# A change to a kernel

A Trainium2 kernel in raw Bass. Each change is traced through the code before it is run; then its result is given, and at the end why.

## The inputs

From the reference program:

~~~python
D_MODEL = 1024
BATCH = 1
SEQ = 256
DEPTH = 1
N_META = 16
D_MIX = D_MODEL
D_HYENA = D_MIX // 2
D_HGRN = D_MIX - D_HYENA
HYENA_ORDER = 2
SHORT_CONV = 3
FILTER_EMB = 33
FILTER_BANDS = (FILTER_EMB - 1) // 2
FILTER_HIDDEN = 64
DECAY_TARGET = 1e-2
FAST_DECAY_PCT = 0.3
SLOW_DECAY_PCT = 1.5
HGRN_HEAD_DIM = 128
HGRN_HEADS = D_HGRN // HGRN_HEAD_DIM
CHUNK = 64
N_GROUPS = 8
EXPERTS_PER_GROUP = 8
N_EXPERTS = N_GROUPS * EXPERTS_PER_GROUP
TOP_K = 2
D_EXPERT = D_MODEL // 2
MOE_BLOCK = 128
D_HYENA_PROJ = (HYENA_ORDER + 1) * D_HYENA
D_HGRN_PROJ = 5 * D_HGRN
D_IN_PROJ = D_HYENA_PROJ + D_HGRN_PROJ
EPS = 1e-6
DEPTH_2 = 2
N_MEM = 256
N_BRANCH = 5
BRANCH_WIDTH = D_MODEL // 2
N_HEADS = 4
HEAD_DIM = BRANCH_WIDTH // N_HEADS
SB_BLOCK = 128
GMLP_BLOCK = 128
GM_GROUPS = 4
CONV_WIDTH = 4
ROPE_BASE = 10000.0
_first_inputs = second_inputs
_narrow_inputs = second_inputs
_drawn_inputs = setup_inputs
def setup_inputs(seed=0):
    out = dict(first_inputs(seed))
    for name, value in second_inputs(seed + 1).items():
        if name != "x":
            out[name + "_2"] = value
    return out
def setup_inputs(seed=0):
    import zlib
    import numpy as np
    out = dict(_drawn_inputs(seed))
    spreads = {}
    factors = {'lb_bwd': 4.615,
     'b_fgate_2': 26.088,
     'hgrn_norm': 3.975,
     'filt_freq': 3.375,
     'hyena_norm': 2.772,
     'norm_ffn': 3.011}
    for name, (base, spread) in spreads.items():
        noise = np.random.default_rng([zlib.crc32(name.encode()), seed]).standard_normal(out[name].shape)
        drawn = base * np.exp(spread * noise) if base else spread * noise
        out[name] = jnp.asarray(drawn.astype(out[name].dtype))
    for name, factor in factors.items():
        out[name] = (out[name] * factor).astype(out[name].dtype)
    return out
~~~

## The kernel

This version passes the check below. Parts that the changes do not touch are left out, as marked.

~~~python
import math
from contextlib import ExitStack
import numpy as np
import concourse.bass as bass
from concourse import mybir
F32 = mybir.dt.float32
I32 = mybir.dt.int32
ALU = mybir.AluOpType
ACT = mybir.ActivationFunctionType
AX = mybir.AxisListType.X
P = 128
D = 1024
# ... lines 13 to 47 left out
WSLOT = 4096
# ... lines 49 to 51 left out
RING = 6
# ... lines 53 to 67 left out
ON_TOKENS = ("sb_v", "ml_v", "rt_v", "gm_v")
# ... lines 69 to 73 left out
U_BANK = (1, 4, 5)
# ... lines 75 to 77 left out
        self.parts, self.at, self.n = [], {}, 0
# ... lines 79 to 82 left out
        self.at[name] = (self.n, a.shape[1])
# ... lines 84 to 123 left out
    for at, kt, qs in ((0, 0, np.arange(SEQ)), (SEQ, 1, np.arange(P, SEQ))):
# ... lines 125 to 197 left out
        self.eng, self.sem, self.base, self.n = eng, sem, 0, 0
# ... lines 199 to 209 left out
    def __init__(self, arena, at=0):
        self.arena, self.at = arena, at
# ... lines 212 to 220 left out
def norm_squares(act, src, squares, done):
    act.activation(squares, src, ACT.Square).then_inc(done, 1)
# ... lines 223 to 229 left out
def build_program(nc, d, spot):
    with ExitStack() as ctx:
        named = {}
        def sem(name):
            if name not in named:
                named[name] = nc.alloc_semaphore(name)
            return named[name]
        ring = ctx.enter_context(nc.sbuf_tensor("ring", [P, RING, WSLOT], F32))
        arena = ctx.enter_context(nc.sbuf_tensor("arena", [P, SHARED_W], F32))
        early = ctx.enter_context(nc.sbuf_tensor("early", [P, WSLOT], F32))
# ... lines 240 to 269 left out
        scratch = ring[:, RING - 2:RING, :].rearrange("p a b -> p (a b)")
# ... lines 271 to 274 left out
        assert m2.at <= 2 * WSLOT
# ... lines 276 to 325 left out
        ly.at = kept_at
        rt_q, rt_k = ly.take(4, SEQ), ly.take(4, SEQ)
        rt_qk = arena[:, kept_at:kept_at + 8 * SEQ]
        ly.at = kept_at + 2 * KD * SEQ
# ... lines 330 to 339 left out
        kept.at = kv_at
# ... lines 341 to 354 left out
        spare = ring[:, RING2:RING, :].rearrange("p a b -> p (a b)")
# ... lines 356 to 380 left out
        assert lw.at <= (RING - RING2) * WSLOT
# ... lines 382 to 386 left out
        lw = Layout(spare, 2 * WSLOT)
        post_sq = lw.take(KD, SEQ)
        merged = lw.take(2, D)
        assert lw.at <= (RING - RING2) * WSLOT
# ... lines 391 to 423 left out
        def unit_slot(u):
            key = unit_key[u]
            return ring[:, SLOT2[key], :] if key < RING2 else ring[:, key, :] if key < RING - 1 else early[:, :]
# ... lines 427 to 430 left out
        def gate_blocks(plan, b):
            lo, hi = (unit_slot(plan.merge_unit + 3 * b + i).rearrange("p (k n) -> p k n", n=D) for i in range(2))
            return lo[:, :, 0:HALF], lo[:, :, HALF:D], hi[:, :, 0:HALF], hi[:, :, HALF:D]
# ... lines 434 to 783 left out
        def layers_act(act):
# ... lines 785 to 787 left out
            for plan in plans:
# ... lines 789 to 791 left out
                def take(name, i, dst, scale=None):
                    j = job(name, i)
                    job_done(act, j)
                    src = ps[:, j % 2, :] if name in ON_TOKENS else ps[:, j % 2, 0:SEQ]
                    if name == "sb_v":
                        scale = pre_col[:, i:i + 1]
                    ins = act.copy(dst, src) if scale is None else act.mul(dst, src, scale)
# ... lines 799 to 991 left out
        def layers_dve(dve):
            vc = Chain(dve, sem("dve_layer_chain"))
            link, tick = vc.link, vc.tick
            for plan in plans:
# ... lines 996 to 1167 left out
                def head_scale(src, tag, y, done):
                    w(f"{tag}_r", 1, 1)
                    link(dve.tensor_tensor(xr(src), xr(src), xr(hn_r), ALU.mult))
                    dve.tensor_tensor(xr(y), xr(y), xr(src), ALU.mult).then_inc(sem(done), 1)
# ... lines 1172 to 1236 left out
                def gather(b, i, out, g, u):
                    w("gate_r", Q, 4 * b + i + 1)
                    if i == 2:
                        w("up_prod", G, 7 * b + 6)
                        src, tile = ps[:, U_BANK[0], :], g
                    else:
                        w("up_q", U, 3 * b + (1, 2, 0, 3)[i])
                        src, tile = u, u
                    if b == 0:
                        dve.tensor_tensor(out, src, g, ALU.mult).then_inc(sem("merged"), 1)
# ... lines 1247 to 1250 left out
                    ins = dve.tensor_tensor(tile, src, g, ALU.mult)
# ... lines 1252 to 1339 left out
        m5 = Layout(ring[:, RING - 3, :])
# ... lines 1341 to 1345 left out
        assert m5.at <= WSLOT
        head_sq, hyena_sq = (spectra[:, i, 0:2, :].rearrange("p a b -> p (a b)").rearrange("p (a b) -> p a b", b=SEQ) for i in range(2))
        def strip_of(n):
            return 4 * UNIT_ORDER[n // 4] + n % 4
        def late_evacuated(eng, n):
            eng.wait_ge(sem("late_out"), n - WOVEN + 1 if n < WOVEN + 4 else 4 + 2 * (n - WOVEN - 3))
        e1 = Layout(arena, free_at)
        xn = e1.take(2, D)
        e1.take(2, NG + NE)
        pick = e1.take(2, NE)
        slot_of = e1.take(2, NE)
        chosen = e1.take(2, NE)
        small = e1.take(24, 16)
        onehot = e1.take(2, P)
        weighted = e1.take(2, P)
        xg = e1.take(KD, P)
        back = e1.take(SEQ)
        gate_e = e1.take(FE)
        mid = e1.take(FE)
        mid_t = e1.take(FE // P, P)
        y_slot = e1.take(D)
        spot_at = free_at + EXPERT_W - FE * 3 - D
        spot_w = arena[:, spot_at:spot_at + WSLOT]
        assert spot_at + WSLOT <= kept_at + 6 * SEQ
        router = Layout(arena, free_at).take(KD, NG + NE)
        assert free_at + KD * (NG + NE) <= forward_end
        tok_col = rstd[:, SEQ:SEQ + 2]
        assert e1.at == free_at + EXPERT_W, e1.at - free_at
        mem_w = [arena[:, at:at + WSLOT] for at in (kept_end, SHARED_W - WSLOT)]
        assert kept_end + WSLOT <= spectra_end - 4 * HALF
        mem_first = spectra[:, 2, :, :].rearrange("p a b -> p (a b)").rearrange("p (a b) -> p a b", b=SEQ)
        mem_sq = [spectra[:, i, 2:4, :].rearrange("p a b -> p (a b)").rearrange("p (a b) -> p a b", b=SEQ) for i in range(2)]
        out_sq = xr(conv[:, 4:HY, :])[:, 0:KD * SEQ].rearrange("p (a b) -> p a b", b=SEQ)
        x_tok = h[:, :, META:T]
        an = a[:, :, 0:SEQ]
        block_one = ExitStack()
        block = block_one.enter_context(nc.Block())
        m6 = Layout(ring[:, RING - 3, :])
        gained = m6.take(KD, T)
        ones_early = m6.take(P)
        eps_early = m6.take(1)
        sum_sq = m6.take(T)
        def job_evacuated(eng, j):
            eng.wait_ge(sem(f"strip_out{j % 2}"), j // 2 + 1)
        def strip_at(j):
            return ps[:, j % 2, 0:T]
        def spectrum_bank(o, i):
            return 2 + (5 * o + i) % 6
        @block.sync
        def _(sp):
            sp.dma_start(xr(h[:, 0:4, :]), d["h"][:, 0:4 * T]).then_inc(sem("in_h0"), 16)
            sp.dma_start(param1, d["param1"]).then_inc(sem("in_param1"), 16)
            first = ring[:, SLOT1[0], :].rearrange("p (s n) -> p s n", s=4)
            for i in range(4):
                sp.dma_start(first[:, i, :], d["w_first"][UNIT_ORDER[0]][:, i * KD * P:(i + 1) * KD * P]).then_inc(sem(f"w1_raw{i}"), 16)
                if i == 0:
                    sp.dma_start(xr(h[:, 4:KD, :]), d["h"][:, 4 * T:KD * T]).then_inc(sem("in_h1"), 16)
                    sp.dma_start(feat[0:33, 0:TZ], d["features"][0:33, 0:TZ]).then_inc(sem("in_feat"), 16)
                    sp.dma_start(fw1[0:33, :], d["filt_w1"]).then_inc(sem("in_feat"), 16)
                    sp.dma_start(fw2[0:64, :], d["filt_w2"]).then_inc(sem("in_feat"), 16)
            for u, unit in enumerate(UNIT_ORDER):
                if u == 0:
                    sp.dma_start(fw3[0:64, :, :], d["filt_w3"].rearrange("k (a b) -> k a b", b=HALF)).then_inc(sem("in_w3"), 16)
                    sp.dma_start(xr(window), d["features"][:, TZ:TZ + 3 * HALF]).then_inc(sem("in_w3"), 16)
                    continue
                if u >= 3:
                    sp.wait_ge(sem("strip"), 4 * (u - 2))
                sp.dma_start(ring[:, SLOT1[u % 3], :], d["w_first"][unit]).then_inc(sem(f"w1_in{u % 3}"), 16)
                if u == 2:
                    sp.dma_start(early[:, :], d["w_experts"][5][:, WSLOT:2 * WSLOT]).then_inc(sem("early_in"), 16)
                if u == 1:
                    sp.dma_start(const, d["const"]).then_inc(sem("in_const"), 16)
                    sp.dma_start(pos_i[:, :], d["positions"].partition_broadcast(P)).then_inc(sem("in_pos"), 16)
                    for l in range(LAYERS):
                        sp.dma_start(param2[:, l * w_param2:(l + 1) * w_param2], d["param2"][l]).then_inc(sem("in_param2"), 16)
                    sp.dma_start(four, d["fourier"]).then_inc(sem("in_four"), 16)
            def expert_pair(v, g, free):
                s = (v + 2) % RING
                sp.wait_ge(sem("unit_free"), free + v + 2)
                src = d["w_experts"][bass.ds(g * 6 + v // 2, 1), :, :].rearrange("a p n -> (a p) n")
                sp.dma_start(ring[:, s:s + 2, :].rearrange("p a n -> p (a n)"), src).then_inc(sem(f"w2_in{s}"), 16)
# ... lines 1427 to 1434 stand in the diff
                s = FIRST_SLOT[v]
                sp.dma_start(ring[:, s, :], unit_rows(v)).then_inc(sem(f"w2_in{s}"), 16)
            sp.wait_ge(sem("z"), 12)
            first_unit(2)
            sp.wait_ge(sem("strip"), STRIPS)
            first_unit(0)
            sp.wait_ge(sem("gate"), NH)
            first_unit(4)
            sp.wait_ge(sem("scan_ps"), 2 * NH)
            first_unit(1)
            sp.wait_ge(sem("mixed_hy"), 4)
            sp.wait_ge(sem("mixed_hg"), NH)
            sp.wait_ge(sem("rstd_mem"), 1)
            sp.dma_start(mem_w[0], d["w_mem"][0]).then_inc(sem("in_mem_w"), 16)
            sp.wait_ge(sem("strip"), STRIPS + 4)
            first_unit(5)
            sp.wait_ge(sem("strip"), STRIPS + KD)
            first_unit(6)
            sp.wait_ge(sem("ss_ffn"), 1)
            sp.dma_start(spot_w, unit_rows(3)).then_inc(sem("spot_in"), 16)
            sp.wait_ge(sem("mem_t0"), KD)
            sp.wait_ge(sem("mem_t1"), KD)
            sp.dma_start(mem_w[1], d["w_mem"][1]).then_inc(sem("in_mem_w"), 16)
            for v, used in ((7, 0), (8, 1), (9, 2), (10, 4)):
                sp.wait_ge(sem("unit_free"), 6 + used + 1)
                first_unit(v)
            for g in range(1, NH + 2):
                for v in range(0, 10, 2):
                    expert_pair(v, g, g * 12 + (g == 1 and v < 4))
                for v in (10, 11):
                    expert_last(v, g, g * 12)
                if g == NH - 1:
                    sp.wait_ge(sem("mem_ps"), NH)
                    sp.dma_start(mem_w[0], d["w_mem"][2]).then_inc(sem("in_mem_w"), 16)
                if g == NH + 1:
                    sp.wait_ge(sem("mem_ps"), NH + 2)
                    sp.dma_start(mem_w[1], d["w_mem"][3]).then_inc(sem("in_mem_w"), 16)
            sp.wait_ge(sem("rounds"), 1)
            n_rounds = sp.value_load(rounds[0:1, 0:1], min_val=1, max_val=SEQ // CAP)
            with sp.Fori(NH + 2, n_rounds * NGRP) as it:
                g = sp.snap(it % NGRP)
                for v in range(0, 10, 2):
                    expert_pair(v, g, it * 12)
                for v in (10, 11):
                    expert_last(v, g, it * 12)
            for u in range(RING2):
                sp.wait_ge(sem("unit_free"), n_rounds * (NGRP * 12) + (SLOT2[u] - 2) % RING + 1)
                layer_unit(sp, u)
        @block.tensor
        def _(pe):
            def weights(n):
                if n < RAW:
                    pe.wait_ge(sem(f"w1_raw{n}"), 16)
                elif n % 4 == 0:
                    pe.wait_ge(sem(f"w1_in{n // 4 % 3}"), 16 * (n // 12 + (n // 4 % 3 > 0)))
                return ring[:, SLOT1[n // 4 % 3], :].rearrange("p (s k m) -> p s k m", s=4, k=KD)[:, n % 4]
            def strip(n):
                w = weights(n)
                if n < WOVEN:
                    if n >= 2:
                        job_evacuated(pe, n - 2)
                    out = strip_at(n)
                else:
                    if n > WOVEN:
                        late_evacuated(pe, n - 1)
                    out = ps[:, 3, 0:T]
                for k in range(KD):
                    if n == 0:
                        pe.wait_ge(sem("gained_mix"), k + 1)
                    last = pe.matmul(out, w[:, k, :], (gained if n < RAW else a)[:, k, :], start=(k == 0), stop=(k == KD - 1))
                last.then_inc(sem("strip"), 1)
            strip(0)
            pe.wait_ge(sem("in_feat"), 48)
            pe.matmul(ps[0:64, 2, 0:TZ], fw1[0:33, :], zT[0:33, :], start=True, stop=True).then_inc(sem("hid"), 1)
            pe.wait_ge(sem("sq_mix"), 1)
            pe.matmul(ps[:, 3, 0:T], ones_early, sum_sq, start=True, stop=True).then_inc(sem("ss_mix"), 1)
            strip(1)
            strip(2)
            pe.wait_ge(sem("hid_act"), 1)
            pe.matmul(ps[0:64, 2, 0:TZ], fw2[0:64, :], hid[0:64, :], start=True, stop=True).then_inc(sem("hid"), 1)
# ... lines 1515 to 1662 left out
                    for k in range(KD):
                        last = pe.matmul(ps[:, 7, 0:SEQ], ones, mem_sq[k // 4][:, k % 4, :], start=(k == 0), stop=(k == KD - 1))
                    last.then_inc(sem("ss_mem"), 1)
                pe.wait_ge(sem("scores"), it + 1)
                pe.wait_ge(sem("state"), it + 1)
                if hd >= 1 and not bwd:
                    pe.wait_ge(sem("head"), hd)
                for c in range(NCH):
                    last = pe.matmul(ps[:, out, c * CHH:(c + 1) * CHH], vt[c][0:CHH, hd * P:(hd + 1) * P],
                                     sc_m[0:CHH, b, c * CHH:(c + 1) * CHH], start=(c == 0 and not bwd), stop=False, skip_group_check=True)
                    if c != (NCH - 1 if bwd else 0):
                        i = c if bwd else c - 1
                        last = pe.matmul(ps[:, out, c * CHH:(c + 1) * CHH], states[:, b, i * P:(i + 1) * P],
                                         f_q[:, b, c * CHH:(c + 1) * CHH], start=False, stop=False, skip_group_check=True)
                last.then_inc(sem("scan_ps"), 1)
                if it == 5:
                    pe.wait_ge(sem("z"), 10)
                    head_sum(0)
                    head_sum(1)
            w_out = [weights(STRIPS + n) for n in range(KD)]
            pe.wait_ge(sem("mixed_hy"), 4)
            pe.wait_ge(sem("mixed_hg"), NH - 1)
            for n in range(4):
                for k in range(KD - 1):
                    pe.matmul(ps[:, 4 + n // 2, n % 2 * SEQ:(n % 2 + 1) * SEQ], w_out[n][:, k, :], mixed(k),
                              start=(k == 0 and n % 2 == 0), stop=False, skip_group_check=True)
                if n == 0:
                    head_sum(NH - 1)
            pe.wait_ge(sem("mixed_hg"), NH)
            pe.sem_inc(sem("unit_free"), 4)
            for n in range(4):
                pe.matmul(ps[:, 4 + n // 2, n % 2 * SEQ:(n % 2 + 1) * SEQ], w_out[n][:, KD - 1, :], mixed(KD - 1),
                          start=False, stop=(n % 2 == 1), skip_group_check=True).then_inc(sem("strip"), 1)
            def route(c):
                pe.wait_ge(sem("gained"), c + 1)
                for tt in range(2):
                    last = pe.matmul(ps[:, 2, tt * (NG + NE):(tt + 1) * (NG + NE)], an[:, c, tt * P:(tt + 1) * P], router[:, c, :],
                                     start=(c == 0 and tt == 0), stop=(c == KD - 1), skip_group_check=True)
                if c == KD - 1:
                    last.then_inc(sem("logits_ps"), 1)
                for tt in range(2):
                    last = pe.transpose(ps[:, (3, 6, 4, 5)[c // 4 * 2 + tt], c % 4 * P:(c % 4 + 1) * P], an[:, c, tt * P:(tt + 1) * P], ident)
                    if c % 4 == 3:
                        last.then_inc(sem("xn_ps"), 1)
                pe.wait_ge(sem("sq_ffn"), c + 1)
                for tt in range(2):
                    last = pe.matmul(ps[:, 7, tt:tt + 1], out_sq[:, c, tt * P:(tt + 1) * P], ones[:, 0:1],
                                     start=(c == 0 and tt == 0), stop=(c == KD - 1), skip_group_check=True)
                if c == KD - 1:
                    last.then_inc(sem("ss_ffn"), 1)
            for n in range(4, KD):
                if n >= 6:
                    job_evacuated(pe, WOVEN + n - 2)
                for k in range(KD):
                    last = pe.matmul(ps[:, n % 2, 0:SEQ], w_out[n][:, k, :], mixed(k), start=(k == 0), stop=(k == KD - 1))
                last.then_inc(sem("strip"), 1)
                if n == 5:
                    pe.wait_ge(sem("in_router"), 16)
                    pe.wait_ge(sem("rstd_mem"), 1)
                    for c in range(4):
                        route(c)
                if n == 6:
                    route(4)
                if n == 7:
                    for c in range(5, KD):
                        route(c)
                    pe.sem_inc(sem("unit_free"), 2)
            pe.wait_ge(sem("chosen"), 1)
            pe.wait_ge(sem("tok_col"), 1)
            pe.matmul(ps[:, 7, 0:NE], C("before"), chosen[:, 0, :], start=True, stop=True)
            pe.matmul(ps[:, 7, NE:2 * NE], ones, chosen[:, 0, :], start=True, stop=False)
            pe.matmul(ps[:, 7, NE:2 * NE], C("before"), chosen[:, 1, :], start=False, stop=True)
            pe.matmul(ps[:, 7, 2 * NE:3 * NE], ones, chosen[:, 0, :], start=True, stop=False)
            pe.matmul(ps[:, 7, 2 * NE:3 * NE], ones, chosen[:, 1, :], start=False, stop=True).then_inc(sem("slots_ps"), 1)
            def scatter(it, q):
                pe.wait_ge(sem("y_slot"), 4 * it + q + 1)
                for k in (2 * q, 2 * q + 1):
                    last = pe.matmul(ps[:, 4 + q, (k % 2) * SEQ:(k % 2 + 1) * SEQ], y_slot[:, k * P:(k + 1) * P], back,
                                     start=True, stop=True)
                last.then_inc(sem("scatter_ps"), 1)
            def expert_weights(it, v, first):
                s = FIRST_SLOT.get(v) if first else (v + 2) % RING
                if not first and v == 11:
                    pe.wait_ge(sem("w2_in1"), it * 16 + 16)
                elif not first:
                    pe.wait_ge(sem(f"w2_in{s // 2 * 2}"), it * 32 + (v // RING + 1) * 16)
                elif v == 3:
                    pe.wait_ge(sem("spot_in"), 16)
                    return spot_w
                elif v == 11:
                    pe.wait_ge(sem("early_in"), 16)
                    pe.sem_inc(sem("w2_in0"), 16)
                    return early[:, :]
                else:
                    pe.wait_ge(sem(f"w2_in{s}"), 32 if v >= 7 else 16)
                return ring[:, s, :]
            def expert_group(it, mem_job=None):
                if mem_job == 0:
                    pe.wait_ge(sem("xn"), 4)
                    pe.wait_ge(sem("first_hot"), 1)
                else:
                    pe.wait_ge(sem("onehot"), it + 1)
                    pe.wait_ge(sem("scattered"), 4 * it)
                for k in range(KD):
                    for tt in range(2):
                        last = pe.matmul(ps[:, 4 + k // 4, (k % 4) * P:(k % 4 + 1) * P], xn[:, tt, k * P:(k + 1) * P],
                                         onehot[:, tt, :], start=(tt == 0), stop=(tt == 1))
                last.then_inc(sem("gather_ps"), 1)
                if mem_job == 0:
                    pe.wait_ge(sem("onehot"), 1)
                for tt in range(2):
                    last = pe.transpose(ps[:, 7, tt * P:(tt + 1) * P], weighted[:, tt, :], ident)
                last.then_inc(sem("back_ps"), 1)
                for v in range(8):
                    if v in (0, 2):
                        pe.wait_ge(sem("xg"), 2 * it + 1 + v // 2)
                    w = expert_weights(it, v, mem_job == 0).rearrange("p (k e n) -> p k e n", k=2, n=FE)
                    for k in range(2):
                        for e in range(GRP):
                            last = pe.matmul(ps[CAP * e:CAP * (e + 1), v // 4, :], xg[:, (v % 4) * 2 + k, CAP * e:CAP * (e + 1)],
                                             w[:, k, e, :], start=(v % 4 == 0 and k == 0), stop=(v % 4 == 3 and k == 1))
                    last.then_inc(sem("unit_free"), 1)
                    if v == 3 and mem_job is not None:
                        l, n = mem_job // (NH + 2), mem_job % (NH + 2)
                        pe.wait_ge(sem("in_mem_w"), 32 if l == 0 else 48 if n < NH else 64)
                        pe.wait_ge(sem(f"mem_t{l}"), KD)
                        tokens = an if l else mem_t0
                        t = mem_w[n // NH].rearrange("p (s k m) -> p s k m", s=4, k=KD)
                        for k in range(KD):
                            if n < NH:
                                last = pe.matmul(ps[:, 6, 0:SEQ], t[:, n, k, :], tokens[:, k, :], start=(k == 0), stop=(k == KD - 1))
                            else:
                                m = n - NH
                                last = pe.matmul(ps[:, 6, :], tokens[:, k, m * P:(m + 1) * P], t[:, :, k, :], start=(k == 0), stop=(k == KD - 1))
                        last.then_inc(sem("mem_ps"), 1)
                pe.wait_ge(sem("mid"), it + 1)
                if mem_job is not None:
                    pe.wait_ge(sem("mem_kv"), mem_job + 1)
                for c in range(FE // P):
                    last = pe.transpose(ps[:, 6, c * P:(c + 1) * P], mid[:, c * P:(c + 1) * P], ident)
                last.then_inc(sem("mid_ps"), 1)
                pe.wait_ge(sem("mid_t"), it + 1)
                for v in range(8, 12):
                    if v > 8:
                        scatter(it, v - 9)
# ... lines 1808 to 1813 stand in the diff
                    last.then_inc(sem("unit_free"), 1)
                scatter(it, 3)
            for it in range(PEELED):
                expert_group(it, it)
            pe.wait_ge(sem("rounds"), 1)
            n_rounds = pe.value_load(rounds[0:1, 0:1], min_val=1, max_val=SEQ // CAP)
            with pe.Fori(PEELED, n_rounds * NGRP) as it:
                expert_group(it)
        @block.scalar
        def _(act):
            ac = Chain(act, sem("act_chain"))
            act.preload_act_table_set(LN_EXP)
            for k in range(KD):
                if k % 4 == 0:
                    act.wait_ge(sem(f"in_h{k // 4}"), 16)
                act.activation(a[:, k, :], h[:, k, :], ACT.Square).then_inc(sem("squares"), 1)
            act.wait_ge(sem("ss_mix"), 1)
            norm_rstd(act, ac, rstd, ps[:, 3, 0:T], D, eps_early, sem("rstd_mix"))
            act.wait_ge(sem("hid_arg"), 1)
            act.activation(hid[0:64, :], hid[0:64, :], ACT.Sin).then_inc(sem("hid_act"), 1)
            def log_forget(it):
                hd, bwd, b = it // 2, it % 2, it % 2
                act.activation(f_rel[:, b, :], hg[:, 4 + 4 * bwd + hd, :], ACT.Ln, bias=lb[:, bwd, 0, hd:hd + 1],
                               scale=lb[:, bwd, 1, hd:hd + 1]).then_inc(sem("log_f"), 1)
            def scan_exp(it):
                b = it % 2
                act.wait_ge(sem("cum"), it + 1)
                act.activation(f_q[:, b, :], f_rel[:, b, :], ACT.Exp).then_inc(sem("scan_exp"), 1)
                act.activation(f_kk[:, b, :], f_rel[:, b, :], ACT.Exp, scale=-1.0).then_inc(sem("scan_exp"), 1)
                act.activation(decay[:, b, :], decay[:, b, :], ACT.Exp).then_inc(sem("scan_exp"), 1)
            def conv_stage(n):
                o, part = n // 8, n % 8 - 1
                if part in (0, 1):
                    act.wait_ge(sem("uf_ps"), 3 * o + part + 1)
                    if o:
                        act.wait_ge(sem("conv_ps"), 4)
                    act.copy(uf[:, 1, part, :], ps[:, FOLD_BANK[part][1], :]).then_inc(sem("odd_in"), 1)
            act.wait_ge(sem("hid_arg"), 2)
            act.activation(hid[0:64, :], hid[0:64, :], ACT.Sin).then_inc(sem("hid_act"), 1)
            act.wait_ge(sem("in_const"), 16)
            for n in range(RAW, WOVEN + 1):
                j = strip_of(n)
                if n == 20:
                    act.wait_ge(sem("strip_out0"), 7)
                    log_forget(0)
                if n == 21:
                    scan_exp(0)
                if n == LEAD:
                    for o in range(2):
                        act.wait_ge(sem("spectrum_ps"), 2 * o + 1)
                        for part in range(2):
                            act.copy(spectra[:, 1, 2 * o + part, :], ps[:, spectrum_bank(o, 2 * part + 1), :]).then_inc(sem("odd_part"), 1)
                        act.wait_ge(sem("spectrum_ps"), 2 * o + 2)
                        act.copy(spectra[:, 2, 2 * o, :], ps[:, spectrum_bank(o, 4), :]).then_inc(sem("spectrum_rest"), 1)
                    act.wait_ge(sem("rope_arg"), 2)
                    act.activation(xr(rope), xr(rope), ACT.Sin).then_inc(sem("rope"), 1)
                    act.preload_act_table_set(LN_EXP)
                    act.wait_ge(sem("lb_diff"), 1)
                    act.activation(lb[:, :, 0, :], lb[:, :, 0, :], ACT.Exp).then_inc(sem("lb_exp"), 1)
                act.wait_ge(sem("strip"), n + 1)
                if n == WOVEN:
                    act.wait_ge(sem("convolved"), 5)
                    act.copy(padded[:, j % 4, 1:T + 1], ps[:, 3, 0:T]).then_inc(sem("late_out"), 1)
                elif j < HY:
                    act.wait_ge(sem("convolved"), j - 3)
                    act.copy(padded[:, j % 4, 1:T + 1], strip_at(n)).then_inc(sem(f"strip_out{n % 2}"), 1)
                elif 24 <= j < 28:
                    act.copy(hg[:, j - HY, :], strip_at(n)).then_inc(sem(f"strip_out{n % 2}"), 1)
                else:
                    act.activation(sig[:, n % 2, :], strip_at(n), ACT.Exp, scale=-1.0).then_inc(sem("strip_exp"), 1)
                if n >= LEAD and n % 2:
                    conv_stage((n - LEAD) // 2)
            for c in range(NCH):
                act.wait_ge(sem("vt_ps"), c + 1)
                act.copy(vt[c][0:CHH, :], ps[0:CHH, VT_BANK[c], :]).then_inc(sem("vt"), 1)
            def head_squares(hd):
                act.wait_ge(sem("head"), hd + 1)
                act.activation(head_sq[:, hd, :], hg[:, 4 + hd, META:T], ACT.Square).then_inc(sem("sq_head"), 1)
            def head_rstd(hd):
                act.wait_ge(sem("ss_head"), hd + 1)
# ... lines 1894 to 1969 left out
            def expert_group(it, mem_job=None):
# ... lines 1971 to 1974 left out
                if mem_job is not None:
                    act.wait_ge(sem("mem_ps"), mem_job + 1)
                    l, n = mem_job // (NH + 2), mem_job % (NH + 2)
# ... lines 1978 to 1990 left out
        def _(dve):
# ... lines 1992 to 1995 left out
            def short_conv(j):
# ... lines 1997 to 2000 left out
                src = padded[:, j % 4, :]
                y = conv[:, j, :]
                link(dve.tensor_scalar(y, src[:, 0:T], P1("conv_w", j), P1("conv_b", j), ALU.mult, ALU.add))
                link(dve.scalar_tensor_tensor(y, src[:, 1:T + 1], P1("conv_w", HY + j), y, ALU.mult, ALU.add))
                dve.scalar_tensor_tensor(y, src[:, 2:T + 2], P1("conv_w", 2 * HY + j), y, ALU.mult, ALU.add).then_inc(sem("convolved"), 1)
# ... lines 2006 to 2308 left out
            def of_group(v, tt, g):
                return v[:, tt, bass.ds(g * GRP, GRP)].unsqueeze(2).to_broadcast([P, GRP, CAP])
# ... lines 2311 to 2334 left out
            with dve.Fori(0, n_rounds) as r:
                with dve.Fori(0, NGRP) as g:
# ... lines 2337 to 2342 left out
                    for tt in range(2):
                        mc.tick(dve.scalar_tensor_tensor(hot(tt), slots, C("turn")[:, bass.ds(g, 1)], of_group(slot_of, tt, following), ALU.add, ALU.is_equal))
# ... lines 2345 to 2388 left out
INPUTS = ["const", "fourier", "features", "param1", "filt_w1", "filt_w2", "filt_w3", "h", "w_first", "router",
          "w_experts", "w_mem", "positions", "mem", "w_layers", "param2", "late", "w_if", "gm_ws", "gm_rows"]
# ... lines 2391 to 2394 left out
def units(s):
    return s.reshape(-1, 4, P, KD * P).transpose(0, 2, 1, 3).reshape(-1, P, WSLOT)
def expert_units(gate, up, down):
    out = np.empty((NGRP, 12, P, WSLOT), np.float32)
    for i, w in enumerate((gate, up)):
        out[:, 4 * i:4 * i + 4] = np.asarray(w).reshape(NGRP, GRP, 4, 2, P, FE).transpose(0, 2, 4, 3, 1, 5).reshape(NGRP, 4, P, WSLOT)
    out[:, 8:] = np.asarray(down).reshape(NGRP, GRP, 4, P, 4, SEQ).transpose(0, 4, 3, 2, 1, 5).reshape(NGRP, 4, P, WSLOT)
    return out.reshape(NGRP * 6, 2, P, WSLOT).transpose(0, 2, 1, 3).reshape(NGRP * 6, P, 2 * WSLOT)
def layout(a):
# ... lines 2404 to 2413 left out
    out["w_experts"] = expert_units(a["w_gate"][0], a["w_up"][0], a["w_down"][0])
# ... lines 2415 to 2428 left out
    for l in range(LAYERS):
# ... lines 2430 to 2437 left out
        for n in MERGE_ORDER:
            gate = w_in[:, mg + n * D:mg + (n + 1) * D].reshape(2, 4, P, D).transpose(0, 2, 1, 3).reshape(2, P, WSLOT)
            up = a["w_up_2"][l][n].reshape(4, P, D).transpose(1, 0, 2).reshape(1, P, WSLOT)
# ... lines 2441 to 2467 left out
~~~

## The check

Each version is built for the chip and then run in the instruction-level simulator with its race detector on. The run must end, and the outputs must be finite and agree with the reference within bounds. A version can fail by a data race, a semaphore race, a deadlock, NaN or inf, wrong values, a read of memory that it has not written, or a refusal by the build. The simulator fills memory that was never written with NaN and refuses most reads of bytes that still belong to an earlier tile.

## Change 1, to the kernel above

~~~diff
--- before.py
+++ after.py
@@ -1427,8 +1427,11 @@
             def expert_last(v, g, free):
                 s = (v + 2) % RING
                 sp.wait_ge(sem("unit_free"), free + v + 1)
-                src = d["w_experts"][bass.ds(g * 6 + v // 2, 1), :, v % 2 * WSLOT:(v % 2 + 1) * WSLOT].rearrange("a p n -> (a p) n")
-                sp.dma_start(ring[:, s, :], src).then_inc(sem(f"w2_in{s}"), 16)
+                for i in range(1 if v == 10 else 2):
+                    lo, hi = (0, WSLOT) if v == 10 else (i * WSLOT // 2, (i + 1) * WSLOT // 2)
+                    at = v % 2 * WSLOT
+                    src = d["w_experts"][bass.ds(g * 6 + v // 2, 1), :, at + lo:at + hi].rearrange("a p n -> (a p) n")
+                    sp.dma_start(ring[:, s, lo:hi], src).then_inc(sem("second_half" if i else f"w2_in{s}"), 16)
             def unit_rows(v):
                 return d["w_experts"][v // 2][:, v % 2 * WSLOT:(v % 2 + 1) * WSLOT]
             def first_unit(v):
@@ -1808,6 +1811,8 @@
                     w = expert_weights(it, v, mem_job == 0).rearrange("p (c e n) -> p c e n", c=4, n=SEQ)
                     q = v - 8
                     for c in range(4):
+                        if v == 11 and c == 2 and mem_job != 0:
+                            pe.wait_ge(sem("second_half"), it * 16)
                         for e in range(GRP):
                             last = pe.matmul(ps[CAP * e:CAP * (e + 1), 2 + q % 2, 0:SEQ], mid_t[:, c, CAP * e:CAP * (e + 1)],
                                              w[:, c, e, :], start=(c == 0), stop=(c == 3))
~~~

### Trace

1. Hunks in order.
 - `expert_last` on SP: unit 10 keeps one DMA of `WSLOT` columns. Unit 11 becomes two DMAs of `WSLOT // 2` columns into `ring[:, s, lo:hi]`. The first increments `w2_in{s}`; the second increments the new semaphore `second_half`.
 - `expert_group` on PE: before `c == 2` of `v == 11`, when `mem_job != 0`, a wait `second_half >= it * 16` is added. No buffer, bank or shape is new.

2. Source and destination ranges.
 - For v = 10, s = 12 % 6 = 0, `at` = 0 and lo, hi = 0, 4096, which matches the old slice. The loop runs once with i = 0, so `w2_in0` is incremented.
 - For v = 11, s = 13 % 6 = 1 and `at` = 4096. With i = 0, lo, hi = 0, 2048 and the source is 4096:6144. With i = 1, lo, hi = 2048, 4096 and the source is 6144:8192.
 - `layout` gives rows of `2 * WSLOT` = 8192, so 8192 is the exact end. The two halves cover the slot with no gap or overlap, and each source offset matches its destination. The merge `(a p)` has a = 1 and the old row pitch, so it stays regular.

3. Does the wait sit at the first read of the second half? The weight view is `"p (c e n) -> p c e n", c=4, n=SEQ`, with 4096 = 4 * 4 * 256, so one c is 1024 columns. c = 0 and 1 read 0:2048; c = 2 begins at 2048, which is `WSLOT // 2`. The wait stands before the e loop of c = 2, and c = 3 follows on the same engine.

4. Does the first half still have its wait? `expert_weights` for v = 11 outside the first group does `pe.wait_ge(sem("w2_in1"), it * 16 + 16)`. The i = 0 DMA still adds 16 to `w2_in1` per group, so that count is unchanged by the diff. The unit landing in slot 1 for the first group lies behind `FIRST_SLOT`, which is not printed but not altered either.

5. Values of `second_half`, starting at 0.
 - g = 1 brings it to 16, and PE at it = 1 waits for 16.
 - g = 3 brings 48, and it = 3 waits for 48.
 - The static loop `range(1, NH + 2)` covers g = 1 to 5, ending at 80. The dynamic loop starts at `NH + 2` = 6, giving 96 for it = 6, where the wait is 96.
 - At the last it = N - 1 (N = `n_rounds * NGRP`) the total is 16(N - 1), equal to the wait.
 - It = 0 has `mem_job == 0`, reads `early[:, :]`, and skips the wait. In the `Fori`, `mem_job` is None, so `None != 0` holds and the wait is issued. `it * 16` is the same kind of expression as `it * 32` in `expert_weights`.

6. Can increments of two groups mix on `second_half`? The Trainium skill's DMA page warns that two DMAs in flight on one semaphore can satisfy a wait early. The DMA for group g + 1 follows `unit_free >= (g + 1) * 12 + 12`. PE adds 6 before the experts (4 and 2), so unit u of group g finishes at 6 + 12g + u + 1. The threshold 12(g + 1) + 12 is therefore unit 5 of group g + 1, issued after PE passed group g's `second_half` wait. At most one such DMA is outstanding. The two halves of one unit carry different semaphores, so they do not mix either.

7. Is slot 1 free when both halves are written? Its previous occupant in the same group is unit 5, loaded by `expert_pair(4, ...)` into slots 0 and 1. For g = 1 the wait is 12 + 11 + 1 = 24 = 6 + 12 + 6, the completion of unit 5. The increment is attached to the last matmul, and matmuls complete in program order per the TensorE page. Both DMAs come after that one wait on SP.

8. After the loop, `layer_unit` refills slots. Slot 1 has `(1 - 2) % 6 + 1` = 6, so SP needs 12N + 6, which is unit 11 of the last group. Its matmuls came after the `second_half` wait, so the late half has landed before any overwrite.

9. Could the added wait stall? SP issues i = 1 directly after i = 0, with no wait between, so PE's wait depends only on a DMA already released by unit 5. The `scatter(it, 2)` call before unit 11 waits on `y_slot`, which does not depend on c = 2 of unit 11. The pause falls inside an accumulation group in bank 3; no other PE instruction is inserted there, and flags are unchanged.

10. Weighing: no fault was found. The riskiest access is the read of `ring[:, 1, 2048:4096]`, closed by `pe.wait_ge(sem("second_half"), it * 16)` together with the `unit_free` wait that keeps one load in flight. The remaining doubt is unprinted code, such as the semaphore total. The forecast is a pass.

Verdict before the run: it passes the check (chance of passing: 94 in 100).

### Result

The version passed the check.

## Why change 1 passed

A near version failed with a semaphore race:

~~~text
SemaphoreRace: PE (I-1602) waits for semaphore $136 w2_in1 >= 32, which can be met by SP (I-128) (incremented it to 32) and also by SP (I-129) (incremented it to 48): on hardware the wait may pass after either.
~~~

From that version to this one:

~~~diff
--- before.py
+++ after.py
@@ -1432,5 +1432,5 @@
                     at = v % 2 * WSLOT
                     src = d["w_experts"][bass.ds(g * 6 + v // 2, 1), :, at + lo:at + hi].rearrange("a p n -> (a p) n")
-                    sp.dma_start(ring[:, s, lo:hi], src).then_inc(sem(f"w2_in{s}"), 16)
+                    sp.dma_start(ring[:, s, lo:hi], src).then_inc(sem("second_half" if i else f"w2_in{s}"), 16)
             def unit_rows(v):
                 return d["w_experts"][v // 2][:, v % 2 * WSLOT:(v % 2 + 1) * WSLOT]
@@ -1747,5 +1747,5 @@
                 s = FIRST_SLOT.get(v) if first else (v + 2) % RING
                 if not first and v == 11:
-                    pe.wait_ge(sem("w2_in1"), it * 32)
+                    pe.wait_ge(sem("w2_in1"), it * 16 + 16)
                 elif not first:
                     pe.wait_ge(sem(f"w2_in{s // 2 * 2}"), it * 32 + (v // RING + 1) * 16)
@@ -1813,5 +1813,5 @@
                     for c in range(4):
                         if v == 11 and c == 2 and mem_job != 0:
-                            pe.wait_ge(sem("w2_in1"), it * 32 + 16)
+                            pe.wait_ge(sem("second_half"), it * 16)
                         for e in range(GRP):
                             last = pe.matmul(ps[CAP * e:CAP * (e + 1), 2 + q % 2, 0:SEQ], mid_t[:, c, CAP * e:CAP * (e + 1)],
~~~

The place most easily broken is the pair of loads that SP issues back to back, with no wait between them, into `ring[:, 1, :]`. Here each half has its own semaphore: `"second_half" if i else f"w2_in{s}"`. On `w2_in1` the first half of group 1 makes 32, one earlier increment of 16 being implied by the message, and PE waits `it * 16 + 16` = 32. On `second_half` group 1 makes 16, and PE waits `it * 16` = 16 before `c == 2`, the first column block at 2048.

In the near version both halves incremented `w2_in1`. The message names SP (I-128) taking it to 32 and SP (I-129) taking it to 48, and PE's wait for 32 (`it * 32` at it = 1) can be met by either. The deciding rule is in the message and also on the DMA page: two DMAs in flight on one semaphore can fill a count before the earlier one has landed, so each needs its own when a wait counts only the earlier one and nothing orders the later one after that wait or after the earlier one's increment. On a chip PE could then read stale weights (not run).

Loads of successive groups do not overlap on either semaphore: `unit_free` holds the next group's loads until unit 5 of that group is done, after PE has passed both waits of the group before.

The trace in hindsight. Step 6 decided it: it put the two halves on different semaphores, cited the page's warning, and showed one load per semaphore in flight; 12(g + 1) + 12 = 6 + 12(g + 1) + 6 recounts to unit 5. Step 4 rested on the left-out `FIRST_SLOT` for the base of `w2_in1`; the near version's 32 and 48 imply a base of 16, which fits `it * 16 + 16`. Step 10 left the semaphore total open, and the pass settles that for the build.

To carry over. When one load is split into DMAs issued without a wait between them and the consumer waits for the parts separately, check that each part has its own semaphore, then recount every wait, including the base left by earlier loads.
